# A change to a kernel

A Trainium2 kernel in raw Bass. Each change is traced through the code before it is run; then its result is given, and at the end why.

## The inputs

From the reference program:

~~~python
D_MODEL = 1024
BATCH = 1
SEQ = 512
DEPTH = 2
N_A_LAYERS = DEPTH // 2
N_B_LAYERS = DEPTH - N_A_LAYERS
HGRN_EXPAND = 128
HGRN_HEADS = D_MODEL // HGRN_EXPAND
HGRN_DK = HGRN_EXPAND
HGRN_DV = D_MODEL // HGRN_HEADS
HGRN_CHUNK = 64
MLA_HEADS = 16
MLA_NOPE = 128
MLA_ROPE = 64
MLA_V = 128
MLA_Q_LORA = 256
MLA_KV_LORA = 256
ROPE_THETA = 10000.0
QBLOCK = 128
D_FF = 4 * D_MODEL
EPS = 1e-6
DEPTH_2 = 1
ATT_HEADS = 16
ATT_HEAD_DIM = 64
KV_LATENT = 128
IDX_HEADS = 8
IDX_DIM = 64
TOPK_MAX = 256
Q_BLOCK = 128
REL_BUCKETS = 32
REL_MAX_DIST = 128
SSM_INNER = 2 * D_MODEL
SSM_HEAD_DIM = 64
SSM_HEADS = SSM_INNER // SSM_HEAD_DIM
SSM_GROUPS = 4
SSM_HEADS_PER_GROUP = SSM_HEADS // SSM_GROUPS
SSM_STATE = 128
SSM_CONV = 4
SSM_CHUNK = 128
SSM_XBC = SSM_INNER + 2 * SSM_GROUPS * SSM_STATE
FFN_DIM = 2816
FFN_CONV = 3
IN_COLS = sum(IN_SPLITS)
_drawn_inputs = setup_inputs
def setup_inputs(seed=0):
    out = dict(first_inputs(seed))
    for name, value in second_inputs(seed + 1).items():
        if name != "x":
            out[name + "_2"] = value
    return out
def setup_inputs(seed=0):
    import zlib
    import numpy as np
    out = dict(_drawn_inputs(seed))
    spreads = {}
    factors = {'hgrn_g_norm': 3.061,
     'mla_norm': 8.0,
     'mla_q_norm': 8.0,
     'kv_in_norm': 6.525,
     'kv_norm': 6.883,
     'kv_norm_2': 4.536,
     'conv_ssm_b_2': 7.754,
     'conv_ffn_b_2': 8.0,
     'd_skip_2': 3.829,
     'ssm_norm_2': 4.352,
     'norm_ffn_2': 2.923}
    for name, (base, spread) in spreads.items():
        noise = np.random.default_rng([zlib.crc32(name.encode()), seed]).standard_normal(out[name].shape)
        drawn = base * np.exp(spread * noise) if base else spread * noise
        out[name] = __import__('jax').numpy.asarray(drawn.astype(out[name].dtype))
    for name, factor in factors.items():
        out[name] = (out[name] * factor).astype(out[name].dtype)
    return out
~~~

## The kernel

This version passes the check below. Parts that the changes do not touch are left out, as marked.

~~~python
from contextlib import ExitStack
import numpy as np
import concourse.bass as bass
from concourse import mybir
from concourse.alu_op_type import AluOpType as ALU
ACT = mybir.ActivationFunctionType
AX = mybir.AxisListType
F32 = mybir.dt.float32
F32R = mybir.dt.float32r
I32 = mybir.dt.int32
P = 128
D = 1024
S = 512
# ... lines 14 to 29 left out
STREAM = [
    ("hgrn_q", 64), ("hgrn_f", 64), ("hgrn_g", 64), ("hgrn_i", 64), ("hgrn_o", 64),
    ("mlp0_up0", 128), ("mlp0_down0", 128), ("mlp0_up1", 128), ("mlp0_down1", 128),
    ("kv", 32), ("dq", 16), ("mla", 4 * 32), ("mla_o", 128),
# ... lines 34 to 43 left out
def whole_tiles(first, n):
    return [(first + t, None) for t in range(n)]
def half_pairs(first, pairs):
    return [(first + 2 * p, kh) for kh in range(2) for p in range(pairs)]
# ... lines 48 to 52 left out
MLA_ORDER = half_pairs(FIRST["kv"], 2) + whole_tiles(FIRST["dq"], 2)
# ... lines 54 to 59 left out
MLA_AHEAD = 3
# ... lines 61 to 93 left out
for _key, _us in {
        ("first", 0): "a0", ("first", 3): "a1", ("first", 6): "a2",
# ... lines 96 to 105 left out
E_KEYS = [("first", i) for i in range(8)] + [(g, p, i) for g, p in HEAD_STEPS for i in (1, 2, 3)]
# ... lines 107 to 111 left out
for _kind, _g, _m in BLOCK_B:
    if _kind in SECTION:
        B_ORDER.append((FIRST[SECTION[_kind]] + _m, None))
    elif _kind == "o" and _m % 2 == 0:
# ... lines 116 to 148 left out
def build(nc, stream, cols, rope, bucket, w_uk2, w_uv2, x_in, rel_bias, toep_dram, out):
    ctx = ExitStack()
    with ctx:
        BASE = 16512
        def at(name, kb, shape, dt=F32):
            return nc.alloc_sbuf_tensor_at(name, shape, dt, offset=BASE + int(kb * 1024))
        def sem(name):
            return ctx.enter_context(nc.semaphore(name))
# ... lines 157 to 183 left out
        tile_full, tile_free, relu_free = sem("tile_full"), sem("tile_free"), sem("relu_tile_free")
        tile_act, tile_dve = sem("tile_act"), sem("tile_dve")
        flow_counts, bank_ring = [0, 0, 0, 0, 0], []
        class Flow:
            def __init__(self, name, tiles, more=""):
# ... lines 189 to 193 left out
                self.free, self.f0 = (relu_free, free_act) if "b" in more else (tile_free, free_dve)
                flow_counts[3 if "b" in more else 4] += tiles
                self.ring = bank_ring[-4:]
                bank_ring.extend((self.free, self.f0 + m + 1) for m in range(tiles))
# ... lines 198 to 207 left out
        hrr = at("hgrn_o_rstd", 44, [P, 2, S])
        hrs, hos = at("hgrn_rstd", 196, [P, S]), at("hgrn_o_sq", 10, [P, S])
        hrc, hd128 = at("hgrn_rstd_col", 58, [P, ST]), at("hgrn_decay128", 58.25, [P, HEADS, ST])
        xsq, xnt = at("x_squares", 108, [P, KT, S]), at("x_gained", 124, [P, 4, S])
        lb, oml = at("hgrn_lb", 204, [P, 8]), at("hgrn_oml", 204.25, [P, 8])
        lbt = at("hgrn_lbt", 204.5, [P, 3, 8])
        HH = D_FF // P // 2
        uh, ul = at("hidden_hi", 108, [P, HH, S], F32R), at("hidden_lo", 140, [P, HH, S], F32R)
        ur = [at("relu0", 172, [P, 4, S]), at("relu1", 76, [P, 4, S])]
        ut = [at("relu_sq0", 180, [P, 4, S]), at("relu_sq1", 84, [P, 4, S])]
        xhb, xlb = at("x_mlp_hi", 172, [P, KT, S], F32R), at("x_mlp_lo", 188, [P, KT, S], F32R)
        rstd2, scaled = at("mlp_rstd2", 10, [P, S]), at("mlp_scaled", 8, [P, S])
        xh2, xl2 = at("x2_hi", 108, [P, KT, S], F32R), at("x2_lo", 124, [P, KT, S], F32R)
        nt2, hsq2 = at("next_gained", 44, [P, 4, S]), at("next_squares", 52, [P, 4, S])
        gk = [at("mla_gk0", 140, [P, 4, S]), at("mla_gk1", 148, [P, 4, S])]
        gq = [at("mla_gq0", 156, [P, 4, S]), at("mla_gq1", 164, [P, 4, S])]
        rraw = [at(f"rope_raw{x}", kb, [P, S]) for x, kb in enumerate((138, 124))]
        rqh = [at(f"mla_rope_hi{x}", kb, [P, S], F32R) for x, kb in enumerate((180, 8, 126))]
        rql = [at(f"mla_rope_lo{x}", kb, [P, S], F32R) for x, kb in enumerate((182, 10, 128))]
        gv = at("mla_gv", 172, [P, ST, 4 * P])
        ckv, cq = at("mla_ckv", 148, [P, 2, S]), at("mla_cq", 152, [P, 2, S])
        krr = at("mla_k_rope_raw", 164, [P, 2, S])
        mnt, msq = at("latent_gained", 156, [P, 2, S]), at("latent_squares", 160, [P, 2, S])
        rstd_h, rstd_c, rstd_q = (at("rstd_kv_in", 172, [P, S]), at("rstd_ckv", 174, [P, S]),
                                  at("rstd_cq", 176, [P, S]))
# ... lines 233 to 238 stand in the diff
        moh_a, mol_a = at("mla_o_hi", 76, [P, 12, S], F32R), at("mla_o_lo", 100, [P, 12, S], F32R)
        moh_b, mol_b = at("mla_o_hi3", 140, [P, 4, S], F32R), at("mla_o_lo3", 156, [P, 4, S], F32R)
        moh = [moh_a[:, j, :] for j in range(12)] + [moh_b[:, j, :] for j in range(4)]
        mol = [mol_a[:, j, :] for j in range(12)] + [mol_b[:, j, :] for j in range(4)]
        mpr, mpt = at("mla_probs", 44, [P, 3, S]), at("mla_probs_t", 50, [P, ST, S])
        mmx, mnm = at("mla_row_max", 58, [P, 64]), at("mla_neg_max", 58.25, [P, 64])
        mrs, mri = at("mla_row_sum", 58.5, [P, 64]), at("mla_row_inv", 58.75, [P, 64])
        spill = nc.dram_tensor("projections", (56, P, S), F32, kind="Internal").ap()
        gain12, half_conv = at("gain_product", 207, [P, 8]), at("half_conv", 207.03125, [P, 120])
        half_norm = at("half_ssm_norm", 207.5, [P, 16])
        gain12_cols = [gain12[:, m:m + 1] for m in range(8)]
        hsq3, sqsum2 = at("next_squares2", 188, [P, 4, S]), at("square_sum2", 200, [P, S])
        row1, row2 = at("rstd_final", 160, [P, S]), at("rstd_mix", 162, [P, S])
        row12, rowt = at("rstd_both", 164, [P, S]), at("mean_mix", 166, [P, S])
        row_c = at("rstd_c", 168, [P, S])
        dqi, dki = at("dsa_qidx", 140, [P, 4, S]), at("dsa_kidx", 154, [P, S])
        dsmall, dcraw = at("dsa_small", 148, [P, S]), at("dsa_craw", 150, [P, S])
        csq, dre = at("dsa_c_sq", 152, [P, S]), at("dsa_relu", 92, [P, 4, S])
        boh, rb = at("bucket_onehot", 196, [BUCKETS, DISTS]), at("rel_bias", 197.5, [BUCKETS, AHEADS])
        drow = at("bias_row", 172, [AHEADS, DISTS])
        dsc, dwk, dm8 = at("dsa_score", 44, [P, 3, S]), at("dsa_work", 50, [P, 3, S]), at("dsa_max8", 56, [P, 3, 8])
        sz = at("ssm_softplus", 104, [P, 6, P])
        dq2 = at("dsa_q", 76, [P, 8, S])
        ath, atl = at("att_hi", 76, [P, 8, S], F32R), at("att_lo", 92, [P, 8, S], F32R)
        dql, dsm = at("dsa_qlat", 140, [P, 3, S]), at("dsa_selected", 148, [P, ST, S])
# ... lines 264 to 321 left out
        def _(e):
# ... lines 323 to 334 left out
            def first_low(half):
                cut = slice(512 * half, 512 * half + 512)
# ... lines 337 to 355 left out
        flow = {n: Flow(n, mt, more) for n, mt, more in (
            ("hgrn_o", 8, ""), ("mlp0_up0", 16, "ab"), ("mlp0_down0", 8, ""), ("mlp0_up1", 16, "ab"),
            ("mlp0_down1", 8, ""), ("kv", 3, ""), ("mla_o", 8, ""), ("mlp1_up0", 16, "ab"),
# ... lines 359 to 361 left out
        def weight_reader(e):
            pos = [0]
            class Reader:
                fresh = False
                def block(self, i=None, stride=0):
# ... lines 367 to 374 left out
                    elif pos[0] == BLK // 2:
# ... lines 376 to 390 left out
        def product(e, w, out, rh, rl, first, last, i=None, stride=0):
            wh, wl = w.block(i, stride)
            mm = e.matmul(out, wh, rh, start=first, stop=False)
# ... lines 394 to 396 left out
        def linear_pe(e, w, f, rh, rl, kb, mt, body, source=None, banks=4, done=0):
            iters = mt // body
            def tiles_of(i):
                for m in range(body):
                    if i is None:
                        e.wait_ge(*(f.ring[m] if m + done < 4 else (f.free, f.f0 + done + m - 3)))
                    else:
                        e.wait_ge(f.free, body * i + (f.f0 + done + m - 3))
                    for k in range(kb):
                        if source is not None and m == 0:
                            e.wait_ge(source[0], source[1] + k + 1)
                        mm = product(e, w, bank[m % banks][:, :], rh[:, k, :], rl[:, k, :],
                                     k == 0, k == kb - 1, i, body * kb // BLK)
                    mm.then_inc(f.full, 1)
            if iters == 1:
                tiles_of(None)
            else:
                with e.Fori(0, iters) as i:
                    tiles_of(i)
                w.skip((iters - 1) * body * kb)
        def looped(e, mt, body, step):
            with e.Fori(0, mt // body) as i:
                for m in range(body):
                    step(body * i + m, m)
        nx_summed = sem("next_square_summed")
        nx_gain, nx_hi, nx_lo = sem("next_gained"), sem("next_hi"), sem("next_lo")
        nx_sq, nx_sum, nx_full, nx_rstd = sem("next_squared"), sem("next_summed"), sem("next_sum_full"), sem("next_rstd")
# ... lines 424 to 429 stand in the diff
        xs_sq, xs_nt, xs_hi, xs_lo = sem("x_squared"), sem("x_gained"), sem("x_hi_ready"), sem("x_lo_ready")
        hr_sum, hr_row, hr_col, hr_done = sem("x_sum_full"), sem("x_rstd_ready"), sem("x_rstd_col_full"), sem("x_rstd_col")
        hm_full, hm_free = sem("hgrn_m_full"), sem("hgrn_m_free")
        hm_z, hm_sig = sem("hgrn_z_ready"), sem("hgrn_sig_ready")
        hv_full, hv_free_a, hv_free_d = sem("hgrn_v_full"), sem("hgrn_v_free_act"), sem("hgrn_v_free_dve")
        lb_ready, lb_exp = sem("lb_shifted"), sem("lb_exp")
        qk_ready, lv_full, lv_used = sem("hgrn_pair_ready"), sem("level_full"), sem("level_used")
        lv_next = sem("level_operands")
        kt_full, kt_nat, up_full, up_st = sem("keys_t_full"), sem("keys_nat"), sem("update_full"), sem("states_ready_or_ffn_gate")
        oo_full, oo_sum = sem("head_out_full"), sem("head_sum_full")
        oo_sq, oo_raw = sem("head_out_sq_or_ffn_first_tap"), sem("head_out_gated_or_ffn_tanh")
        oo_rr = sem("head_rstd")
        oo_rs, oo_og = sem("head_sum_read"), sem("head_normed_or_ffn_product")
        oo_hi, oo_lo = sem("head_or_ffn_hi"), sem("head_or_ffn_lo")
        hgrn_o_flow = flow["hgrn_o"]
        flow["mlp0_up0"].ring = [(hgrn_o_flow.free, hgrn_o_flow.f0 + n) for n in (7, 8, 3)] + [(oo_rs, 8)]
        at_p, at_t, at_c = sem("probs_ready"), sem("probs_t_full"), sem("probs_t_copied")
        at_o, at_oc = sem("fifth_bank_full"), sem("fifth_bank_read")
        ix_full, ix_relu, ix_used = sem("idx_full"), sem("idx_relu"), sem("idx_used")
        sm_ready, sm_pe, sm_nat, ki_ready = sem("small_ready"), sem("small_products"), sem("small_nat"), sem("kidx_ready")
        SMALL_T, C_SUM, BIAS_ROW, C_T = 1, 2, 3, 4
        c_sq, c_rstd, c_ready = sem("c_squared"), sem("c_rstd"), sem("c_ready")
        tb_row = sem("bias_row_ready")
        dt_pe, dt_act, dt_dve = sem("dt_pe"), sem("dt_act"), sem("dt_dve")
        uv_hi, at_lo = sem("att_hi"), sem("att_lo")
# ... lines 455 to 470 left out
        def chunk(c):
            return slice(c * P, (c + 1) * P)
# ... lines 473 to 493 left out
        for _s in range(MLA_ITEMS + MLA_AHEAD):
# ... lines 495 to 515 left out
        def rope_slot(pair):
            return 0 if pair % 2 == 0 else 1 + pair // 2 % 2
# ... lines 518 to 533 left out
        def _(e):
            w = weight_reader(e)
            e.drain().then_inc(slots_free, LOOK)
            def hgrn():
# ... lines 538 to 590 left out
                def head_sum(hh):
# ... lines 592 to 594 left out
                    elif hh:
# ... lines 596 to 659 left out
                fo = flow["hgrn_o"]
                def out_products(m, first, last):
                    for k in range(first, last):
# ... lines 663 to 668 left out
                for m, (free, n) in enumerate([(hm_z, 23), (hm_z, 24), (hv_free_a, 4), (kt_nat, 8), (up_st, 8), (oo_raw, 8)]):
                    e.wait_ge(free, n)
# ... lines 671 to 675 left out
                    elif m == 1:
                        outputs(7)
                        head_sum(6)
                    elif m == 2:
# ... lines 680 to 682 left out
                for m in (6, 7):
                    e.wait_ge(fo.free, fo.f0 + m - 5)
                    out_products(m, 0, 8)
            hgrn()
            def mlp(n):
                t, (xa, xb) = (T_MLP0, T_MLP1)[n], ((xh, xl), (xhb, xlb))[n]
                f = flow[f"mlp{n}_up0"]
                for kh in range(2):
                    for m in range(4):
                        if kh == 0:
                            e.wait_ge(*(f.ring[m] if m < 4 else (f.free, f.f0 + m - 3)))
# ... lines 694 to 702 left out
                linear_pe(e, w, f, xa, xb, 8, 12, 4, done=4)
                linear_pe(e, w, flow[f"mlp{n}_down0"], uh, ul, 16, 4, 4, (tile_dve, f.b0 + 4))
                linear_pe(e, w, flow[f"mlp{n}_down0"], uh, ul, 16, 4, 4, done=4)
                f = flow[f"mlp{n}_up1"]
                linear_pe(e, w, f, xa, xb, 8, 4, 4)
                linear_pe(e, w, f, xa, xb, 8, 12, 4, done=4)
                linear_pe(e, w, flow[f"mlp{n}_down1"], uh, ul, 16, 4, 4, (tile_dve, f.b0 + 4))
                linear_pe(e, w, flow[f"mlp{n}_down1"], uh, ul, 16, 4, 4, done=4)
            mlp(0)
            def mla():
                f = flow["kv"]
# ... lines 714 to 718 left out
                def unit(u):
# ... lines 720 to 733 left out
                    elif kind == "v":
# ... lines 735 to 737 left out
                        for k in range(2):
                            cols_ = slice(512 * k, 512 * k + 512)
# ... lines 740 to 743 left out
                    elif kind == "r":
# ... lines 745 to 747 left out
                        for k in range(2):
                            b = slice((2 * j + k) * P, (2 * j + k + 1) * P)
# ... lines 750 to 786 left out
                def scores(n):
# ... lines 788 to 795 left out
                    x = rope_slot(n // 8)
# ... lines 797 to 812 left out
                for n in range(MLA_ITEMS + MLA_AHEAD):
                    if n < MLA_ITEMS:
                        scores(n)
                    m = n - MLA_AHEAD
# ... lines 817 to 828 left out
                f = flow["mla_o"]
                e.wait_ge(at_c, MLA_ITEMS)
                for m in range(8):
                    e.wait_ge(*(f.ring[m] if m < 4 else (f.free, f.f0 + m - 3)))
# ... lines 833 to 839 left out
            def latent_query(o, j):
                r = slice(64 * (j % 2), 64 * (j % 2) + 64)
# ... lines 842 to 855 left out
            def unit(u, halfway=None):
# ... lines 857 to 859 left out
                if (kind, g) == ("o", 3):
                    if j >= 4:
                        e.wait_ge(nx_lo, 8 * T_OUT + j - 3)
                    elif j >= 2:
                        e.wait_ge(un_dve, freed_before(UNIT_AT["o", 2, 7] + 1)[1])
                elif (kind, g) == ("ys", 3):
                    pass
                elif by_act(u - 2):
# ... lines 868 to 873 left out
                elif kind == "ql":
# ... lines 875 to 877 left out
                elif kind == "ys":
                    e.wait_ge(y_sum, 3 * g + 3)
                    mm = e.matmul(o[:, :], ones, ysum[:, :], start=True, stop=True)
                elif kind == "a":
# ... lines 882 to 887 left out
                elif kind == "o":
# ... lines 889 to 898 left out
            def projections():
                f = flow["dsa_in"]
                for kh in range(2):
                    for m in range(4):
                        if kh == 0:
                            e.wait_ge(*(f.ring[m] if m < 4 else (f.free, f.f0 + m - 3)))
# ... lines 905 to 910 left out
                        elif m == 3:
# ... lines 912 to 916 left out
                for s in range(8):
# ... lines 918 to 936 left out
                    for n in range(3 * s, 3 * s + 3):
                        i, j = n // 8 + 1, n % 8
                        r = slice(64 * (j % 2), 64 * (j % 2) + 64)
# ... lines 940 to 1006 left out
            def state_space():
# ... lines 1008 to 1045 left out
                def prep(g, task):
# ... lines 1047 to 1057 left out
                    elif kind == "B":
# ... lines 1059 to 1069 left out
                for i, task in enumerate(PREP):
# ... lines 1071 to 1074 left out
                    units("first", i)
# ... lines 1076 to 1100 left out
                f = flow["w_out"]
                for g in range(2):
                    for kh in range(2):
                        for m in range(4):
                            if kh == 0:
                                e.wait_ge(*(f.ring[m] if g == 0 else (f.free, f.f0 + m + 1)))
# ... lines 1107 to 1115 left out
            def ffn():
                fw = flow["w_out"]
                for kh in range(2):
                    for m in range(4):
                        if kh == 0:
                            e.wait_ge(fw.free, fw.f0 + m + 5)
# ... lines 1122 to 1127 left out
                        elif m == 3:
# ... lines 1129 to 1135 left out
                f = flow["ffn_down"]
# ... lines 1137 to 1150 left out
        def _(e):
# ... lines 1152 to 1245 left out
            def mlp(n):
                t, xa = (T_MLP0, T_MLP1)[n], (xh, xhb)[n]
                next_act(t, xa, gains(f"mlp_norm{n}", 8))
                e.wait_ge(nx_full, SUMMED[t] + 1)
                e.activation(rstd2[:, :], bank[7][:, :], ACT.Ln, scale=1.0 / D, bias=col("eps"))
                e.drain()
                e.activation(rstd2[:, :], rstd2[:, :], ACT.Exp, scale=-1.0).then_inc(nx_rstd, 1)
                r_ = ur[n]
                for k in range(2):
                    f = flow[f"mlp{n}_up{k}"]
                    def step(m, j):
                        e.wait_ge(f.full, m + (f.n0 + 1))
                        e.wait_ge(f.b, m + (f.b0 + 1))
                        e.activation(r_[:, j, :], bank[j][:, :], ACT.Relu).then_inc(f.free, 1)
                        e.drain()
                        e.activation(uh[:, m, :], r_[:, j, :], ACT.Square).then_inc(f.a, 1)
                    looped(e, 16, 4, step)
                if n == 0:
                    next_act(T_KV, xh, gains("kv_in_norm", 8))
            e.dma_start(rp[:, :, :], rope).then_inc(extra_loaded, 16)
            mlp(0)
            def mla():
                def row(dst, b, n, full, count, done):
                    e.preload_act_table(ACT.Ln)
                    e.wait_ge(full, count)
# ... lines 1271 to 1280 stand in the diff
                    for k in range(2):
                        e.wait_ge(la_gain, 2 * n + k + 1)
                        e.activation(oh[:, k, :], mnt[:, k, :], ACT.Copy).then_inc(la_hi, 1)
                def unit(u):
                    kind, g, j = UNITS[u]
                    e.wait_ge(un_full, u + 1)
                    if kind == "k":
                        e.activation(gk[g % 2][:, j, :], bank[6 + u % 2][:, :], ACT.Copy).then_inc(un_act, 1)
# ... lines 1289 to 1296 stand in the diff
                        e.activation(gv[:, j, :], bank[6 + u % 2][:, :], ACT.Copy).then_inc(un_act, 1)
                def out_hi(hh):
                    e.wait_ge(mo_full, hh + 1)
                    e.activation(moh[hh], bank[5][:, :], ACT.Copy).then_inc(mo_hi, 1)
                def rope_high(pair):
                    e.wait_ge(rope_full, 1 + pair + 1)
                    e.activation(rqh[rope_slot(pair)][:, :], rraw[pair % 2][:, :], ACT.Copy).then_inc(rope_hi, 1)
                next_act(T_MLA, xh2, gains("mla_norm", 8))
                row(rstd_h, 7, D, nx_full, 2, nx_rstd)
                latent(0, ckv, ckh, rstd_c)
                latent(1, cq, cqh, rstd_q)
                unit(7)
                e.wait_ge(rope_full, 1)
                for x in range(2):
                    e.activation(krh[x][:, :], krr[:, 0, :], ACT.Copy, scale=own_half[:, x:x + 1]).then_inc(rope_hi, 1)
                for u in range(8, 15):
                    unit(u)
                rope_high(0)
                unit(15)
                for n in range(MLA_ITEMS + MLA_AHEAD):
                    m = n - MLA_AHEAD
                    if m >= 0:
                        i = m % 4
                        e.wait_ge(at_t, m + 1)
                        if i == 0 and m >= 4:
                            e.wait_ge(mo_full, m // 4)
                        e.activation(mpt[:, 0:i + 1, chunk(i)],
                                     bank[3 + m % 2][:, 0:(i + 1) * P].rearrange("p (k q) -> p k q", q=P),
                                     ACT.Copy).then_inc(at_c, 1)
                    x = n - 1
                    if 0 <= x < MLA_ITEMS:
                        w = (x % 4 + 1) * P
                        e.wait_ge(at_m, x + 1)
                        if x >= 3:
                            e.wait_ge(at_t, x - 2)
                        e.activation(mpr[:, x % 3, 0:w], bank[x % 3][:, 0:w], ACT.Exp, scale=MLA_SCALE,
                                     bias=mnm[:, x:x + 1], accum_out=mrs[:, x:x + 1]).then_inc(at_e, 1)
                    for u in STEP_UNITS[n]:
# ... lines 1335 to 1342 stand in the diff
            mla()
            mlp(1)
            for dst, src in ((boh, bucket), (rb, rel_bias), (wuk, w_uk2), (wuv, w_uv2)):
                e.dma_start(dst[:], src).then_inc(extra_loaded, 16)
            def spill_store(x):
                kind, _, m = SPILLED[x]
                if kind in ("ga", "gs"):
                    e.wait_ge(sp_act, SPILL_COUNT[x])
                else:
                    e.wait_ge(sp_dve, SPILL_COUNT[x])
                e.dma_start(spill[SPILL_ROW[kind] + m], so[:, x % SPILL_SLOTS, :]).then_inc(sp_done[x % SPILL_SLOTS], 16)
            def spill_first(u):
                x = SPILL_AT[UNITS[u]]
                kind, _, m = UNITS[u]
                b = bank[6 + u % 2][:, :]
                e.wait_ge(un_full, u + 1)
                if kind in ("ga", "gs"):
                    if x >= SPILL_SLOTS:
                        e.wait_ge(sp_done[x % SPILL_SLOTS], 16 * (x // SPILL_SLOTS))
                    e.activation(so[:, x % SPILL_SLOTS, :], b, ACT.Tanh, scale=0.5).then_inc(un_act, 1)
                    e.drain().then_inc(sp_act, 1)
                elif kind == "z":
                    if DVE_SPILLS[x]:
                        e.wait_ge(sp_dve, DVE_SPILLS[x])
                    e.activation(th[x % 2][:, :], b, ACT.Tanh, scale=0.5).then_inc(cv_th, 1)
# ... lines 1368 to 1377 left out
            def unit(u):
# ... lines 1379 to 1387 left out
                elif kind == "ql":
                    e.wait_ge(un_full, u + 1)
                    e.activation(dql[:, 0, :], b, ACT.Copy).then_inc(un_act, 1)
                elif kind == "dq":
# ... lines 1392 to 1398 left out
            def projections():
# ... lines 1400 to 1440 left out
                for n, x in enumerate(C_UNITS):
                    unit(UNIT_AT[x])
                    if n == 5:
                        e.wait_ge(dt_pe, 1)
                        for x in range(2):
                            rows_ = slice(32 * x, 32 * x + 32)
# ... lines 1447 to 1495 left out
            def state_space():
# ... lines 1497 to 1527 left out
                def square(n):
# ... lines 1529 to 1532 left out
                    elif g:
# ... lines 1534 to 1555 left out
                for i, task in enumerate(PREP):
                    if task == "B":
                        natural_b(0)
                    units("first", i)
# ... lines 1560 to 1601 left out
            def ffn():
# ... lines 1603 to 1617 left out
                f = flow["ffn_down"]
                for m in range(8):
                    e.wait_ge(f.free, f.f0 + m + 1)
# ... lines 1621 to 1636 left out
        def _(e):
            tt, ts, stt = e.tensor_tensor, e.tensor_scalar, e.scalar_tensor_tensor
# ... lines 1639 to 1647 left out
            def next_square(t, j):
# ... lines 1649 to 1654 left out
                else:
                    e.drain()
                    mm = tt(sqsum[:, :], sqsum[:, :], hsq2[:, j % 4, :], ALU.add)
                    if two:
                        mm = tt(sqsum2[:, :], sqsum2[:, :], hsq3[:, j % 4, :], ALU.add)
# ... lines 1660 to 1662 left out
            def residual_next(name, t, gain, oh, ol, scale=None, banks=(0, 1, 2, 3, 0, 1, 2, 3)):
                f = flow[name]
                for m in range(9):
                    if m < 8:
                        e.wait_ge(f.full, f.n0 + m + 1)
                        if scale is None:
                            mm = tt(h[:, m, :], bank[banks[m]][:, :], h[:, m, :], ALU.add).then_inc(f.free, 1)
                        else:
                            tt(scaled[:, :], bank[banks[m]][:, :], scale[:, :], ALU.mult).then_inc(f.free, 1)
                            e.drain()
                            tt(h[:, m, :], scaled[:, :], h[:, m, :], ALU.add)
# ... lines 1674 to 1682 left out
            def hgrn():
# ... lines 1684 to 1686 left out
                for j in range(8):
                    e.wait_ge(x_loaded[j // 2], 16)
                    ts(xnt[:, j % 4, :], h[:, j, :], col("hgrn_norm", j), None, ALU.mult).then_inc(xs_nt, 1)
# ... lines 1690 to 1693 left out
                tt(lbt[:, 2, :], lbt[:, 0, :], lbt[:, 1, :], ALU.add)
# ... lines 1695 to 1699 left out
                ts(oml[:, :], lb[:, :], -1.0, 1.0, ALU.mult, ALU.add)
                e.drain()
                ts(oml[:, :], oml[:, :], 0.5, None, ALU.mult)
                e.drain()
                tt(lb[:, :], lb[:, :], oml[:, :], ALU.add)
# ... lines 1705 to 1708 left out
                def finish(m):
# ... lines 1710 to 1712 left out
                    if kind < 2:
                        f = hf[:, p % 2, kind, :]
                        ts(f, hsg[:, m % 2, :], oml[:, hh:hh + 1], lb[:, hh:hh + 1], ALU.mult, ALU.add)
                        e.drain()
                        ts(hks[:, hh, :], f, -1.0, 1.0, ALU.mult, ALU.add).then_inc(hm_free, 1)
                    else:
                        mm = stt(hqs[:, hh, :], hsg[:, m % 2, :], 1.0, hz[:, m % 2, :], ALU.add, ALU.mult).then_inc(hm_free, 1)
                        if kind == 3:
                            e.drain().then_inc(qk_ready, 1)
                def finish_gate(r):
                    e.wait_ge(hm_sig, 16 + r + 1)
                    stt(hgt[:, r, :], hsg[:, r % 2, :], 1.0, hz[:, r % 2, :], ALU.add, ALU.mult).then_inc(hm_free, 1)
                def level(p, n):
                    k0 = banks_before(SLOT_AT[p, n])
                    pair = slice(2 * p, 2 * p + 2)
                    if n == 0:
# ... lines 1729 to 1732 left out
                        tt(hqs[:, pair, :], hqs[:, pair, :], hf[:, p % 2, :, :], ALU.mult)
# ... lines 1734 to 1753 left out
                def states(hh):
# ... lines 1755 to 1759 left out
                    for c in range(1, ST - 1):
                        e.drain()
                        mm = stt(st[:, c, :], st[:, c - 1, :], hd128[:, hh, c:c + 1], bank[5][:, chunk(c)],
                                 ALU.mult, ALU.add)
# ... lines 1764 to 1773 left out
                for u in range(32):
# ... lines 1775 to 1780 left out
                    elif p and m == 0:
# ... lines 1782 to 1789 left out
                for n in range(2):
# ... lines 1791 to 1793 left out
                    for t in (1, 3):
                        e.wait_ge(hv_full, 4 * n + t + 1)
                        ts(hv[:, t, 512 * n:512 * (n + 1)], bank[t][:, :], hrc[:, t:t + 1], None,
# ... lines 1797 to 1825 left out
            def mlp(n):
                t = (T_MLP0, T_MLP1)[n]
                r_, t_ = ur[n], ut[n]
                for k in range(2):
                    f = flow[f"mlp{n}_up{k}"]
                    def step(m, j):
                        e.wait_ge(f.free, m + (f.f0 + 1))
# ... lines 1833 to 1837 left out
                    if k == 0:
                        e.wait_ge(nx_rstd, t + 1 if t == 0 else 3)
                        fd = flow[f"mlp{n}_down0"]
                        def step_down(m, j):
                            e.wait_ge(fd.full, m + (fd.n0 + 1))
                            tt(scaled[:, :], bank[j][:, :], rstd2[:, :], ALU.mult).then_inc(fd.free, 1)
                            e.drain()
                            tt(h[:, m, :], scaled[:, :], h[:, m, :], ALU.add)
                            e.drain()
                        looped(e, 8, 4, step_down)
                if n == 0:
                    residual_next("mlp0_down1", T_KV, gains("kv_in_norm", 8), xh, xl, rstd2)
                else:
                    tt(gain12[:, :], col("final_norm", 0, 8), col("norm_mix", 0, 8), ALU.mult)
                    ts(half_conv[:, 0:96], col("conv_ssm", 0, 96), 0.5, None, ALU.mult)
                    ts(half_conv[:, 96:120], col("conv_ssm_b", 0, 24), 0.5, None, ALU.mult)
                    ts(half_norm[:, :], col("ssm_norm", 0, 16), 0.5, None, ALU.mult)
                    e.drain()
                    residual_next("mlp1_down1", T_DSA, gain12_cols, xh, xl, rstd2)
            mlp(0)
            def mla():
                def latent(n, src, gain, rstd_row, oh, ol):
                    e.wait_ge(la_rstd, n + 1)
                    for k in range(2):
                        stt(mnt[:, k, :], src[:, k, :], col(gain, k), rstd_row[:, :],
                            ALU.mult, ALU.mult).then_inc(la_gain, 1)
                    for k in range(2):
                        e.wait_ge(la_hi, 2 * n + k + 1)
                        tt(ol[:, k, :], mnt[:, k, :], oh[:, k, :].bitcast(F32), ALU.subtract).then_inc(la_lo, 1)
                def unit(u):
                    kind, g, j = UNITS[u]
                    b = bank[6 + u % 2][:, :]
                    e.wait_ge(un_full, u + 1)
                    if kind == "d":
                        tt(cq[:, j, :], b, rstd_h[:, :], ALU.mult).then_inc(un_dve, 1)
# ... lines 1873 to 1907 stand in the diff
                    tt(rql[x][:, :], rraw[pair % 2][:, :], rqh[x][:, :].bitcast(F32), ALU.subtract).then_inc(rope_done, 1)
                def out_low(hh):
                    e.wait_ge(mo_hi, hh + 1)
                    tt(mol[hh], bank[5][:, :], moh[hh].bitcast(F32), ALU.subtract).then_inc(mo_lo, 1)
                for j in range(8):
                    next_low(T_MLA, j, gains("mla_norm", 8), xh2, xl2)
                f = flow["kv"]
                e.wait_ge(nx_rstd, 2)
                for m in range(3):
                    e.wait_ge(f.full, f.n0 + m + 1)
                    tt(ckv[:, m, :] if m < 2 else krr[:, 0, :], bank[m][:, :], rstd_h[:, :], ALU.mult).then_inc(f.free, 1)
                    if m < 2:
                        e.drain().then_inc(la_raw, 1)
                for x in range(2):
# ... lines 1922 to 1936 stand in the diff
                for x in range(2):
# ... lines 1938 to 1946 stand in the diff
                    if 0 <= m < MLA_ITEMS:
                        w = (m % 4 + 1) * P
                        e.wait_ge(at_e, m + 1)
                        e.reciprocal(mri[:, m:m + 1], mrs[:, m:m + 1])
                        e.drain()
                        ts(mpr[:, m % 3, 0:w], mpr[:, m % 3, 0:w], mri[:, m:m + 1], None, ALU.mult).then_inc(at_p, 1)
                    if n < MLA_ITEMS:
                        w = (n % 4 + 1) * P
                        e.wait_ge(at_s, n + 1)
# ... lines 1956 to 1964 stand in the diff
                residual_next("mla_o", T_MLP1, gains("mlp_norm1", 8), xhb, xlb)
            mla()
            mlp(1)
            def spill_first(u):
                x = SPILL_AT[UNITS[u]]
                kind, _, m = UNITS[u]
                b = bank[6 + u % 2]
                if kind == "z":
                    e.wait_ge(cv_th, TANH_COUNT[x])
                    if x >= SPILL_SLOTS:
                        e.wait_ge(sp_done[x % SPILL_SLOTS], 16 * (x // SPILL_SLOTS))
                    stt(so[:, x % SPILL_SLOTS, :], th[x % 2][:, :], 1.0, b[:, :], ALU.add, ALU.mult).then_inc(un_dve, 1)
                    e.drain().then_inc(sp_dve, 1)
                elif kind == "xb":
                    e.wait_ge(cv_acc, CONV_COUNT[x])
                    a = ca[:, x % 2, :]
                    for k in (2, 1, 0):
                        lag = 3 - k
                        mm = stt(a[:, lag:S], b[:, 0:S - lag], half_conv[:, 24 * k + m:24 * k + m + 1], a[:, lag:S],
                                 ALU.mult, ALU.add)
                        if k:
                            e.drain()
                    mm.then_inc(un_dve, 1)
                    e.drain().then_inc(cv_sum, 1)
            def spill_second(x):
                kind, _, m = SPILLED[x]
                if kind == "xb":
# ... lines 1992 to 1994 left out
                    stt(so[:, x % SPILL_SLOTS, :], th[x % 2][:, :], 1.0, ca[:, x % 2, :], ALU.add,
                        ALU.mult).then_inc(sp_dve, 1)
            def add_scaled(u):
# ... lines 1998 to 2004 left out
                tt(acc[:, j, :], b, acc[:, j, :], ALU.add).then_inc(un_dve, 1)
            def unit(u):
# ... lines 2007 to 2013 left out
                elif kind == "a":
                    e.wait_ge(un_full, u + 1)
                    e.wait_ge(g_loaded[j % 2], 16 * (j // 2) + 16)
                    stt(mg[:, j, :], gates[:, j % 2, :], 1.0, b, ALU.add, ALU.mult).then_inc(un_dve, 1)
                    e.drain().then_inc(att_used, 1)
                elif kind == "o" and g == 0:
# ... lines 2020 to 2023 left out
                elif kind == "o" and g < 3:
                    add_scaled(u)
            def top_keys():
# ... lines 2027 to 2038 left out
                for i in range(1, ST):
                    wd = (i + 1) * P
                    ts(dsm[:, i, 0:wd], dwk[:, i - 1, 0:wd], TAKEN / 2, NEG, ALU.is_ge, ALU.mult)
# ... lines 2042 to 2044 left out
            def time_steps():
                tt(z3(0), dnat[:, :, 96:P], col("dt_bias", 0, 32).unsqueeze(1).broadcast_to([P, ST, 32]), ALU.add)
# ... lines 2047 to 2049 left out
            def time_steps_rest():
                e.wait_ge(dt_act, 1)
                z0, z1, z2, z4, z5 = (sz[:, k, :] for k in (0, 1, 2, 4, 5))
                ts(z1, z2, 2.0, None, ALU.add)
# ... lines 2054 to 2060 left out
                ts(z5, z1, 1.0 / 15, 1.0 / 13, ALU.mult, ALU.add)
                for k in (11, 9, 7, 5, 3, 1):
# ... lines 2063 to 2065 left out
                    ts(z5, z5, 1.0 / k, None, ALU.add)
# ... lines 2067 to 2069 left out
                ts(z5, z5, 2.0, None, ALU.mult)
                ts(z0, z0, 0.0, None, ALU.max)
                e.drain()
                tt(sdt[:, :, :], z3(5), z3(0), ALU.add)
# ... lines 2074 to 2077 left out
            def time_sums():
                e.wait_ge(dt_pe, 1)
                e.wait_ge(dt_act, 2)
                for x in range(2):
                    rows_ = slice(64 + 32 * x, 96 + 32 * x)
# ... lines 2083 to 2089 left out
                ts(nsac[:, :, :], sac[:, :, :], -1.0, None, ALU.mult)
                e.drain().then_inc(dt_dve, 1)
            def projections():
# ... lines 2093 to 2099 left out
                f = flow["dsa_in"]
                for m in range(4):
                    e.wait_ge(f.full, f.n0 + m + 1)
                    tt(dsmall[:, :] if m == 0 else dqi[:, m - 1, :], bank[m][:, :], row12[:, :], ALU.mult).then_inc(f.free, 1)
# ... lines 2104 to 2120 left out
                def index_scores(n):
# ... lines 2122 to 2128 left out
                    if j == 0:
                        ts(acc_, dre[:, n % 4, 0:wd], wcol, None, ALU.mult).then_inc(ix_used, 1)
                    else:
                        e.drain()
                        stt(acc_, dre[:, n % 4, 0:wd], wcol, acc_, ALU.mult, ALU.add).then_inc(ix_used, 1)
                    if j == 7:
                        e.drain()
                        tt(dsc[:, i - 1, chunk(i)], dsc[:, i - 1, chunk(i)], col("neg", 0, P), ALU.add)
# ... lines 2137 to 2150 left out
            def sparse_attention():
                n0 = MLA_ITEMS
                for n in range(len(D_STEPS)):
                    if n < D_ITEMS:
# ... lines 2155 to 2161 left out
                        tt(near, near, bias[:, ::-1], ALU.add)
                        e.drain()
                        e.tensor_tensor_reduce(out=b[:, 0:wd], in0=b[:, 0:wd], in1=dsm[:, i, 0:wd], scale=-1.0,
                                               scalar=-NEG, op0=ALU.add, op1=ALU.min,
                                               accum_out=mnm[:, n:n + 1]).then_inc(at_m, 1)
                    m = n - 1
                    if 0 <= m < D_ITEMS:
# ... lines 2169 to 2172 left out
                        ts(mpr[:, m % 3, 0:wd], mpr[:, m % 3, 0:wd], mri[:, m:m + 1], None, ALU.mult).then_inc(at_p, 1)
# ... lines 2174 to 2183 left out
            def state_space():
# ... lines 2185 to 2189 left out
                def take_y(n):
# ... lines 2191 to 2197 left out
                    stt(bank[2][:, :], sx[g % 2][:, p, :], col("d_skip", n), bank[2][:, :], ALU.mult, ALU.add)
                    e.drain()
                    tt(bank[2][:, P:S], bank[2][:, P:S], sea[:, P:S], ALU.add).then_inc(sg_yd, 1)
# ... lines 2201 to 2205 left out
                def sum_y(n):
                    g, p = n // 4, n % 4
                    e.wait_ge(y_sq, n + 1)
                    if p == 1:
                        if g:
                            e.wait_ge(un_full, UNIT_AT["ys", g - 1, 0] + 1)
                        tt(ysum[:, :], usq[:, 0, :], usq[:, 1, :], ALU.add).then_inc(y_sum, 1)
                    elif p:
                        e.drain()
                        tt(ysum[:, :], ysum[:, :], usq[:, p % 2, :], ALU.add).then_inc(y_sum, 1)
# ... lines 2216 to 2228 left out
                def prep(g, task):
                    g8 = slice(8 * g, 8 * g + 8)
# ... lines 2231 to 2235 left out
                    elif kind == "B":
                        decayed_x(g, 0)
                        decayed_x(g, 1)
                    else:
# ... lines 2240 to 2244 left out
                        if c:
                            tt(st[:, c, :], st[:, c, :], bank[4][:, :], ALU.add).then_inc(e_add, 1)
# ... lines 2247 to 2259 left out
                for i, task in enumerate(PREP):
                    prep(0, task)
                    units("first", {3: 0, 5: 3, 7: 6}.get(i, -1))
                for g, p in HEAD_STEPS:
# ... lines 2264 to 2268 left out
                    first = p == 1 and g
                    if first:
# ... lines 2271 to 2274 left out
                    if tasks[0] and not first:
# ... lines 2276 to 2294 left out
                for m in range(9):
                    if m < 8:
# ... lines 2297 to 2302 left out
                        tt(b, b, acc[:, m, :], ALU.add)
                        e.drain()
                        e.wait_ge(g_loaded[m % 2], 16 * (4 + m // 2) + 16)
                        stt(b, gates[:, m % 2, :], 1.0, b, ALU.add, ALU.mult)
                        e.drain()
                        tt(b, b, mg[:, m, :], ALU.add).then_inc(nx_gain, 1)
# ... lines 2309 to 2317 left out
            ts(half_ffn[:, :], col("conv_ffn", 0, 176), 0.5, None, ALU.mult)
            e.wait_ge(nx_rstd, 6)
            def ffn():
                def taps(acc, t, weights):
# ... lines 2322 to 2325 left out
                    for k in (1, 0):
                        lag = 2 - k
                        mm = stt(acc[:, lag:S], b[:, 0:S - lag], weights[:, 44 * k + t:44 * k + t + 1], acc[:, lag:S],
                                 ALU.mult, ALU.add)
# ... lines 2330 to 2332 left out
                for p in range(FT):
# ... lines 2334 to 2337 left out
                    stt(fg[p % 2][:, :], ft[:, :], 1.0, fg[p % 2][:, :], ALU.add, ALU.mult)
# ... lines 2339 to 2342 left out
                f = flow["ffn_down"]
                for m in range(8):
                    e.wait_ge(f.full, f.n0 + m + 1)
                    tt(h[:, m, :], bank[(m + 4) % 8][:, :], h[:, m, :], ALU.add).then_inc(f.free, 1)
                    if m >= 1:
# ... lines 2348 to 2350 left out
                        else:
                            e.drain()
                            mm = tt(sqsum[:, :], sqsum[:, :], hsq[:, (m - 1) % 4, :], ALU.add)
# ... lines 2354 to 2367 left out
def weight_stream(a):
# ... lines 2369 to 2384 left out
    for g in range(4):
        hs = slice(4 * g, 4 * g + 4)
# ... lines 2387 to 2476 left out
~~~

## The check

Each version is built for the chip and then run in the instruction-level simulator with its race detector on. The run must end, and the outputs must be finite and agree with the reference within bounds. A version can fail by a data race, a semaphore race, a deadlock, NaN or inf, wrong values, a read of memory that it has not written, or a refusal by the build. The simulator fills memory that was never written with NaN and refuses most reads of bytes that still belong to an earlier tile.

## Change 1, to the kernel above

~~~diff
--- before.py
+++ after.py
@@ -233,6 +233,7 @@
         ckh, ckl = at("mla_ckv_hi", 184, [P, 2, S], F32R), at("mla_ckv_lo", 188, [P, 2, S], F32R)
         cqh, cql = at("mla_cq_hi", 192, [P, 2, S], F32R), at("mla_cq_lo", 196, [P, 2, S], F32R)
         rp, rsum = at("rope_table", 200, [P, 2, S]), at("rope_sum", 130, [P, S])
+        swap = [rsum, at("rope_swap1", 10, [P, S]), at("rope_swap2", 128, [P, S])]
         krh = [at(f"mla_k_rope_hi{x}", kb, [P, S], F32R) for x, kb in enumerate((204, 134))]
         krl = [at(f"mla_k_rope_lo{x}", kb, [P, S], F32R) for x, kb in enumerate((132, 136))]
         own_half = at("rope_mask", 207.78125, [P, 2])
@@ -424,6 +425,7 @@
         la_raw, la_sq, la_full, la_rstd = sem("latent_raw"), sem("latent_sq"), sem("latent_sum_full"), sem("latent_rstd")
         la_gain, la_hi, la_lo = sem("latent_gained"), sem("latent_hi"), sem("latent_lo")
         un_full, un_act, un_dve = sem("unit_full"), sem("unit_free_act"), sem("unit_free_dve")
+        rope_swapped = [sem("even_halves_exchanged"), sem("odd_halves_exchanged")]
         rope_raw, rope_full, rope_hi, rope_done = sem("rope_raw"), sem("rope_sum_ready"), sem("rope_hi"), sem("rope_lo")
         mo_full, mo_hi, mo_lo = sem("mla_out_full"), sem("mla_out_hi"), sem("mla_out_lo")
         st_pe, st_dve = sem("state_pe"), sem("state_dve")
@@ -1271,10 +1273,17 @@
                     e.activation(dst[:, :], bank[b][:, :], ACT.Ln, scale=1.0 / n, bias=col("eps"))
                     e.drain()
                     e.activation(dst[:, :], dst[:, :], ACT.Exp, scale=-0.5).then_inc(done, 1)
+                def exchange(to, x, j):
+                    for q in range(4):
+                        a, b = slice(32 * q, 32 * q + 32), slice(32 * (q ^ 1), 32 * (q ^ 1) + 32)
+                        e.dma_start(to[a, :], x[b, :]).then_inc(rope_swapped[j], 16)
                 def latent(n, src, oh, rstd_row):
                     for k in range(2):
                         e.wait_ge(la_raw, 2 * n + k + 1)
                         e.activation(msq[:, k, :], src[:, k, :], ACT.Square).then_inc(la_sq, 1)
+                    if n == 0:
+                        e.wait_ge(flow["kv"].free, flow["kv"].f0 + 3)
+                        exchange(krr[:, 1, :], krr[:, 0, :], 0)
                     row(rstd_row, 4 + n, 2 * P, la_full, n + 1, la_rstd)
                     if n:
                         unit(6)
@@ -1289,8 +1298,12 @@
                     elif kind == "q":
                         e.activation(gq[g % 2][:, j, :], bank[6 + u % 2][:, :], ACT.Copy).then_inc(un_act, 1)
                     elif kind == "r":
+                        pair = 2 * g + j
                         e.activation(rraw[j][:, :], bank[6 + u % 2][:, :], ACT.Copy).then_inc(un_act, 1)
                         e.drain().then_inc(rope_raw, 1)
+                        e.wait_ge(rope_raw, pair + 1)
+                        e.wait_ge(rope_full, max(pair, 1))
+                        exchange(swap[rope_slot(pair)], rraw[j], j)
                     else:
                         if g and j == 0:
                             e.wait_ge(mo_full, 4 * g)
@@ -1335,8 +1348,8 @@
                         unit(u)
                     if n == 3:
                         rope_high(1)
-                    if n % 16 in (10, 12) and n < 48:
-                        rope_high(2 * (n // 16 + 1) + n % 16 // 12)
+                    if n % 16 in (11, 15) and n < 48:
+                        rope_high(2 * (n // 16 + 1) + n % 16 // 15)
                     if m >= 4 and m % 4 == 0:
                         out_hi(m // 4 - 1)
                 out_hi(15)
@@ -1873,35 +1886,40 @@
                         e.drain().then_inc(la_raw, 1)
                     else:
                         e.tensor_copy(gk[0][:, j, :], b).then_inc(un_dve, 1)
-                def exchanged(x, first, n):
-                    if first == 0:
-                        e.drain()
-                    for q in range(first, first + n):
-                        a, b = slice(32 * q, 32 * q + 32), slice(32 * (q ^ 1), 32 * (q ^ 1) + 32)
-                        tt(rsum[a], x[b], rp[b, 1, :], ALU.mult)
-                def rotated(x):
-                    exchanged(x, 3, 1)
+                def turned(x, other, j, count):
+                    e.wait_ge(rope_swapped[j], 64 * count)
+                    tt(x, x, rp[:, 0, :], ALU.mult)
+                    tt(other, other, rp[:, 1, :], ALU.mult)
+                def rotated(x, other):
                     e.drain()
-                    tt(x, x, rp[:, 0, :], ALU.mult)
-                    e.drain()
-                    return tt(x, x, rsum[:, :], ALU.add)
+                    tt(x, x, other, ALU.add).then_inc(rope_full, 1)
+                def rope_turned(pair):
+                    turned(rraw[pair % 2][:, :], swap[rope_slot(pair)][:, :], pair % 2,
+                           pair // 2 + (1 if pair % 2 else 2))
+                def rope_rotated(pair):
+                    rotated(rraw[pair % 2][:, :], swap[rope_slot(pair)][:, :])
                 def rope_step(n):
                     s, g = n % 16, n // 16 + 1
                     if n == 1:
-                        e.wait_ge(rope_raw, 2)
-                        exchanged(rraw[1], 0, 3)
+                        rope_turned(1)
                     elif n == 2:
-                        rotated(rraw[1][:, :]).then_inc(rope_full, 1)
+                        rope_rotated(1)
                     elif n == 4:
                         rope_low(1)
-                    if s in (8, 10):
-                        pair = 2 * g + (s - 8) // 2
-                        e.wait_ge(rope_raw, pair + 1)
-                        exchanged(rraw[pair % 2], 0, 3)
-                    elif s in (9, 11):
-                        rotated(rraw[(s - 9) // 2][:, :]).then_inc(rope_full, 1)
-                    if s in (11, 13):
-                        rope_low(2 * g + (s - 11) // 2)
+                    elif s == 1:
+                        rope_low(2 * g - 1)
+                    if n >= 48:
+                        return
+                    if s == 9:
+                        rope_turned(2 * g)
+                    elif s == 10:
+                        rope_rotated(2 * g)
+                    elif s == 13:
+                        rope_low(2 * g)
+                    elif s == 11:
+                        rope_turned(2 * g + 1)
+                    elif s == 14:
+                        rope_rotated(2 * g + 1)
                 def rope_low(pair):
                     x = rope_slot(pair)
                     e.wait_ge(rope_hi, 2 + pair + 1)
@@ -1922,15 +1940,13 @@
                     for q in range(4):
                         e.memset(own_half[32 * q:32 * q + 32, x:x + 1], 1.0 if q // 2 == x else 0.0)
                 e.wait_ge(extra_loaded, 16)
-                ts(rp[:, 1, :], rp[:, 1, :], -1.0, None, ALU.mult)
-                e.drain()
                 unit(0)
                 latent(0, ckv, "kv_norm", rstd_c, ckh, ckl)
                 unit(1)
-                exchanged(krr[:, 0, :], 0, 3)
+                turned(krr[:, 0, :], krr[:, 1, :], 0, 1)
                 for u in (2, 3):
                     unit(u)
-                rotated(krr[:, 0, :]).then_inc(rope_full, 1)
+                rotated(krr[:, 0, :], krr[:, 1, :])
                 for u in (4, 5):
                     unit(u)
                 latent(1, cq, "q_norm", rstd_q, cqh, cql)
@@ -1938,9 +1954,8 @@
                     e.wait_ge(rope_hi, x + 1)
                     stt(krl[x][:, :], krr[:, 0, :], own_half[:, x:x + 1], krh[x][:, :].bitcast(F32), ALU.mult,
                         ALU.subtract).then_inc(rope_done, 1)
-                e.wait_ge(rope_raw, 1)
-                exchanged(rraw[0], 0, 3)
-                rotated(rraw[0][:, :]).then_inc(rope_full, 1)
+                rope_turned(0)
+                rope_rotated(0)
                 rope_low(0)
                 for n in range(MLA_ITEMS + MLA_AHEAD):
                     m = n - 2
@@ -1956,9 +1971,9 @@
                         e.reduce_max(mmx[:, n:n + 1], bank[n % 3][:, 0:w], axis=AX.X)
                         e.drain()
                         ts(mnm[:, n:n + 1], mmx[:, n:n + 1], -MLA_SCALE, None, ALU.mult).then_inc(at_m, 1)
-                    if n < 48:
+                    if n < 50:
                         rope_step(n)
-                    done = n - MLA_AHEAD - 4
+                    done = n - MLA_AHEAD - 5
                     if done >= 0 and done % 4 == 0:
                         out_low(done // 4)
                 out_low(15)
~~~

### Trace

1. The hunks, in order.
 - `swap` holds three [P,S] slots: `rsum` (130 KB), a new one at 10, a new one at 128.
 - There are two new semaphores, `rope_swapped[0..1]`.
 - ACT gains `exchange` (four 32-partition DMAs, +16 each). `latent(0)` calls it on `krr`, and each "r" unit calls it on `rraw[j]`.
 - ACT `rope_high` moves from steps 10/12 to 11/15.
 - DVE `exchanged`/`rotated` become `turned`/`rotated`, with a new `rope_step` table.
 - The negation of `rp[:,1,:]` goes, and the `krr` and pair 0 calls change.
 - `rope_step` runs to n<50, and `out_low` comes one step later.

2. Arithmetic. The old code formed `rsum[a] = x[b] * rp[b,1]` with `rp` negated, so the factor was -rp[b]. The new code forms `other[a] = x[b]` and multiplies by `rp[a,1]`. Does dropping the sign change values? A correct rotation needs -sin on one half and +sin on the other. The old factor -rp[b] gives that only if the loaded table is antisymmetric between the halves, and then -rp[b] = rp[a]. The values agree. `extra_loaded` 16 is still awaited before `rp` is read.

3. The `krr` exchange. DVE writes `krr[:,0,:]` at m=2 with `.then_inc(f.free,1)`; ACT waits for `flow["kv"].f0 + 3`, which is that increment. The DMAs fill all 128 partitions of `krr[:,1,:]` (166–168 KB). An earlier occupant is `hidden_lo` (140–172), read by PE in `mlp0_down1`; PE reached kv only after that, and `f.full` leads to `f.free`. DVE waits `rope_swapped[0]` ≥ 64 before multiplying `krr[:,0,:]` in place, so the DMA read is over. The later `gq1` at 164 is written by ACT, which has waited `rope_full` 1 by then. Ordered.

4. Can one semaphore serve four DMAs and later exchanges? The Trainium skill's DMA page warns that two in-flight DMAs sharing a semaphore can satisfy a partial count early. Here each wait covers the whole batch: 64, then 128 for pair 0 (`0//2+2`), 192 for pair 2; on j=1, 64 for pair 1 and 128 for pair 3. A new batch needs `rope_full >= max(pair,1)`. `rope_full` is 1 after krr and p+2 after pair p, so pair p needs pair p-2 rotated, which itself waited for its full count. Pair 0 needs krr. No two batches overlap on one semaphore.

5. DMA source. `rraw[j]` is written by ACT, then `e.drain().then_inc(rope_raw, 1)`, then ACT waits `rope_raw >= pair + 1`, so the write is complete before the DMA is issued.

6. Do `swap[1]` and `swap[2]` collide with `rql[1]` (10) and `rql[2]` (128)? They are the same bytes. `rope_slot` gives pair 1→1, 3→2, 5→1, 7→2. Within a pair, `rope_rotated` reads swap, then `rope_low` waits `rope_hi`, which follows `rope_full`, before writing `rql`. Across pairs: pair 5's DMA hits `rql[1]`, read by scores of items 8–15. Its r unit belongs to steps 16–31 near s=8..10, where ACT has waited `at_t` for about item 21, far past those scores. Pair 7 against pair 3 (items 24–31) is the same shifted by 16. At 10, `mlp_rstd2` was last read by DVE before `rope_full` 1. At 128, `xl2` was last read for the d units, before any r unit. All close.

7. Could `rraw` be overwritten early now that `rope_low` of odd pairs comes at s=1 of the next group? Pair 3: low at n=17; pair 5 rewrites `rraw[1]` in its r unit. ACT step n has waited `at_m` of item n-1, hence DVE past `rope_step(n-2)`. Any r unit at step 19 or later is safe. `STEP_UNITS` is left out; the old DVE waits at s=8 and 10 for the two r units suggest steps well past that.

8. Loop schedule and deadlock. DVE n=9 `rope_turned(2)` needs ACT's pair 2 exchange. The old wait at n=8 already demanded that r unit, so a step later is looser; pair 3 moves from 10 to 11. The exchange's `rope_full` needs are 2 (pair 0, before the loop) and 3 (n=2). Pair 4 needs 4 (n=10), pair 5 needs 5 (n=14). ACT n=11 `rope_high(2)` waits 4, set at DVE n=10; n=15 `rope_high(3)` waits 5, set at n=14. DVE n=13 `rope_low(2)` needs `rope_hi` 5 from ACT 11; n=17 `rope_low(3)` needs ACT 15. Pair 2's scores start at 16 and pair 3's at 24. Last group: turned(7) at 43, rotated at 46, high at 47, low at n=49 before the `n >= 48` return, and items start at 56. `11→0`, `15→1` in `n % 16 // 15` selects pairs properly. No cycle appears.

9. `out_low`: done = n-8, so head 0 at n=8, head 14 at n=64 within 67 trips, head 15 after the loop. Does PE need bank 5 before scores(8)? The PE lines are left out. ACT copies item 4's transposes after `mo_full` 1, since `mpt` holds a whole head; a head's output product thus fits once per four items, and head 1 needs bank 5 near n=10 or 11. DVE step 8 is earlier. `mo_hi` 1 comes from ACT n=7.

10. Legality. DVE operands now all start at partition 0, the DMAs are SBUF to SBUF in one dtype, and the 32 partitions sit in dim 0. Two more semaphores are allocated in a kernel that shares names such as `states_ready_or_ffn_gate`; the total is not printed, so nothing shows a refusal.

11. No fault follows from the printed lines. The riskiest new access is the DMA into `swap[rope_slot(pair)]` over old `rql` bytes, closed by `e.wait_ge(rope_full, max(pair, 1))` with ACT's preceding `at_t` waits. Residual doubt lies in the unseen `STEP_UNITS`, the PE's bank 5 order and the semaphore total. The forecast is a pass.

Verdict before the run: it passes the check (chance of passing: 77 in 100).

### Result

The version passed the check.

## Why change 1 passed

A near version failed with a data race:

~~~text
RaceCondition: Single-core race (core 0)
READ(x2_lo_98) without proper synchronization with prior op WRITE(rope_sum_127) that updates even_halves_exchanged to 16, but this READ only waited on even_halves_exchanged >= 0. The prior op is SDMA packets on HWDGE queue of Activation (qActDynamicHW) engines 0,1,2,3,4,5,6,7,8,9,10,11,12,13,14,15 (#1 on engine 0).
Prior Instruction I-14912 : ACT DMACopy wait:S[tile_free]>=27 out=[dt.float32@rope_sum_127_set:[[512, 32], [1, 512]]] in=[dt.float32@mla_k_rope_raw_116_set+32768:[[1024, 32], [1, 512]]] queue=qActDynamicHW mode=Copy oob_is_err=True cce_op=AluOpType.bypass single_packet=False ant_dge_precooked=False  update:S[even_halves_exchanged]+=16
[cut]
~~~

From that version to this one:

~~~diff
--- before.py
+++ after.py
@@ -1284,5 +1284,5 @@
                     if n == 0:
                         e.wait_ge(flow["kv"].free, flow["kv"].f0 + 3)
-                        exchange(swap[0], krr[:, 0, :], 0)
+                        exchange(krr[:, 1, :], krr[:, 0, :], 0)
                     row(rstd_row, 4 + n, 2 * P, la_full, n + 1, la_rstd)
                     if n:
@@ -1890,13 +1890,13 @@
                     e.wait_ge(rope_swapped[j], 64 * count)
                     tt(x, x, rp[:, 0, :], ALU.mult)
-                    tt(other[:, :], other[:, :], rp[:, 1, :], ALU.mult)
+                    tt(other, other, rp[:, 1, :], ALU.mult)
                 def rotated(x, other):
                     e.drain()
-                    tt(x, x, other[:, :], ALU.add).then_inc(rope_full, 1)
+                    tt(x, x, other, ALU.add).then_inc(rope_full, 1)
                 def rope_turned(pair):
-                    turned(rraw[pair % 2][:, :], swap[rope_slot(pair)], pair % 2,
+                    turned(rraw[pair % 2][:, :], swap[rope_slot(pair)][:, :], pair % 2,
                            pair // 2 + (1 if pair % 2 else 2))
                 def rope_rotated(pair):
-                    rotated(rraw[pair % 2][:, :], swap[rope_slot(pair)])
+                    rotated(rraw[pair % 2][:, :], swap[rope_slot(pair)][:, :])
                 def rope_step(n):
                     s, g = n % 16, n // 16 + 1
@@ -1944,8 +1944,8 @@
                 latent(0, ckv, "kv_norm", rstd_c, ckh, ckl)
                 unit(1)
-                turned(krr[:, 0, :], swap[0], 0, 1)
+                turned(krr[:, 0, :], krr[:, 1, :], 0, 1)
                 for u in (2, 3):
                     unit(u)
-                rotated(krr[:, 0, :], swap[0])
+                rotated(krr[:, 0, :], krr[:, 1, :])
                 for u in (4, 5):
                     unit(u)
~~~

The easiest place to break was the first exchange. ACT issues it in `latent(0)` right after `e.wait_ge(flow["kv"].free, flow["kv"].f0 + 3)`; that wait and the `la_raw` waits before it cover only the kv tiles, so PE, whose lines are left out, may still have to read `xl2` for the two "d" units. `xl2` is `at("x2_lo", 124, [P, KT, S], F32R)`, eight 2 KB rows at 124 to 140 KB, and `rsum` at 130 is its row 3.

The near version sent this exchange to `swap[0]`, which is `rsum`. Its message names that DMA: source `mla_k_rope_raw`, destination `rope_sum`, wait `tile_free>=27`, against a READ of `x2_lo`. The reader is likely a PE product of a "d" unit.

The passing line `exchange(krr[:, 1, :], krr[:, 0, :], 0)` writes 166 to 168 KB instead, outside `xl2`. The old occupant there, `hidden_lo`, was consumed by `mlp0_down1` before kv.

Pair 0 still uses `rsum`, but later. ACT's first `unit` call follows `e.wait_ge(la_raw, 2 * n + k + 1)` with n=1. That needs counts 3 and 4, which DVE gives after the "d" units.

The rule comes from the message: a DMA's write and another engine's read of the same bytes need a wait that orders the two accesses.

The trace in hindsight. Step 3 decided it: it placed `krr[:,1,:]` at 166–168 KB and closed both the old and the next occupant. Step 6 tested `xl2` only for the slot at 128; the slot at 130, also `xl2`, went unexamined. Step 11 therefore named the `rql` overlap as riskiest, while the near version broke on `x2_lo`. Step 6's "before any r unit" needed no hidden order: `la_raw` 4 precedes every ACT `unit` call; that no later unit in `mla` reads `xl2` stays unprinted. Step 2 assumed an antisymmetric table; steps 6 and 7 rested on the unseen `STEP_UNITS`, step 9 on the unseen PE lines and step 10 on the unseen semaphore total. The pass settles these for the simulator; the chip was not run.

To carry over. When a change gives an existing scratch buffer an earlier writer, list every fixed-offset tensor over its bytes and check that the writer's wait covers their last readers, not merely that its source is ready.
